# A change to a kernel

A Trainium2 kernel in Tile. Each change is traced through the code before it is run; then its result is given, and at the end why.

## The inputs

From the reference program:

~~~python
D_MODEL = 2048
BATCH = 1
SEQ = 256
DEPTH = 1
CTX_LEN = 256
GRID_W = 64
SSD_EXPAND = 2
D_SSD = SSD_EXPAND * D_MODEL
SSD_HEADDIM = 64
SSD_HEADS = D_SSD // SSD_HEADDIM
SSD_GROUPS = 8
SSD_STATE = 128
SSD_CONV = 5
SSD_CHUNK = 128
GN = SSD_GROUPS * SSD_STATE
D_SC = D_MODEL
SC_CONV = 3
PEER_HEADS = 8
PEER_NKEYS = 128
PEER_EXPERTS = PEER_NKEYS * PEER_NKEYS
PEER_TOPK = 16
PEER_DKEY = 256
PEER_DHALF = PEER_DKEY // 2
PEER_BLOCK = 128
N_ADA = 6
EPS = 1e-6
N_XBC = D_SSD + 2 * GN
OFF_DT = N_XBC
OFF_Z = OFF_DT + 2 * SSD_HEADS
OFF_SC = OFF_Z + D_SSD
OFF_GATE = OFF_SC + 3 * D_SC
N_IN = OFF_GATE + 2 * D_MODEL
kernel_name = "hybrid_ssd_shortconv_peer_dit_block"
_drawn_inputs = setup_inputs
def setup_inputs(seed: int = 0) -> dict:
    key = jax.random.key(seed)
    ks = jax.random.split(key, 24)
    def nrm(k, shape, s):
        return jax.random.normal(k, shape, jnp.float32) * s
    dt0 = jnp.exp(jax.random.uniform(ks[10], (DEPTH, 2, SSD_HEADS), jnp.float32,
                                     math.log(1e-3), math.log(1e-1)))
    return {
        "x": nrm(ks[0], (BATCH, SEQ, D_MODEL), 1.0),
        "c": nrm(ks[1], (BATCH, D_MODEL), 1.0),
        "ctx": nrm(ks[2], (BATCH, CTX_LEN, D_MODEL), 1.0),
        "c_ctx": nrm(ks[3], (D_MODEL,), 1.0),
        "w_ada": nrm(ks[4], (DEPTH, D_MODEL, N_ADA * D_MODEL), D_MODEL ** -0.5),
        "b_ada": nrm(ks[5], (DEPTH, N_ADA * D_MODEL), 0.02),
        "norm1_g": 1.0 + nrm(ks[6], (DEPTH, D_MODEL), 0.02),
        "norm2_g": 1.0 + nrm(ks[7], (DEPTH, D_MODEL), 0.02),
        "w_in": nrm(ks[8], (DEPTH, D_MODEL, N_IN), D_MODEL ** -0.5),
        "ssd_conv_w": nrm(ks[9], (DEPTH, SSD_CONV, N_XBC), SSD_CONV ** -0.5),
        "ssd_conv_b": nrm(ks[11], (DEPTH, N_XBC), 0.02),
        "ssd_dt_bias": dt0 + jnp.log(-jnp.expm1(-dt0)),
        "ssd_A_log": jnp.log(jax.random.uniform(ks[12], (DEPTH, 2, SSD_HEADS), jnp.float32, 1.0, 16.0)),
        "ssd_D": 1.0 + nrm(ks[13], (DEPTH, SSD_HEADS), 0.02),
        "ssd_norm_g": 1.0 + nrm(ks[14], (DEPTH, D_SSD), 0.02),
        "ssd_w_out": nrm(ks[15], (DEPTH, D_SSD, D_MODEL), D_SSD ** -0.5),
        "sc_conv_w": nrm(ks[16], (DEPTH, SC_CONV, D_SC), SC_CONV ** -0.5),
        "sc_w_out": nrm(ks[17], (DEPTH, D_SC, D_MODEL), D_SC ** -0.5),
        "w_o": nrm(ks[18], (DEPTH, D_MODEL, D_MODEL), D_MODEL ** -0.5),
        "peer_w_q": nrm(ks[19], (DEPTH, D_MODEL, PEER_HEADS * PEER_DKEY), D_MODEL ** -0.5),
        "peer_keys": nrm(ks[20], (DEPTH, PEER_HEADS, 2, PEER_NKEYS, PEER_DHALF), PEER_DHALF ** -0.5),
        "peer_u": nrm(ks[21], (DEPTH, PEER_EXPERTS, D_MODEL), D_MODEL ** -0.5),
        "peer_v": nrm(ks[22], (DEPTH, PEER_EXPERTS, D_MODEL), PEER_HEADS ** -0.5),
        "final_g": 1.0 + nrm(ks[23], (D_MODEL,), 0.02),
    }
def setup_inputs(seed=0):
    import zlib
    import numpy as np
    out = dict(_drawn_inputs(seed))
    spreads = {}
    factors = {'ctx': 15.551,
     'norm2_g': 3.73,
     'ssd_conv_b': 6.087,
     'ssd_D': 23.569,
     'ssd_norm_g': 5.535,
     'final_g': 24.971,
     'c_ctx': 2.676}
    for name, (base, spread) in spreads.items():
        noise = np.random.default_rng([zlib.crc32(name.encode()), seed]).standard_normal(out[name].shape)
        drawn = base * np.exp(spread * noise) if base else spread * noise
        out[name] = __import__('jax').numpy.asarray(drawn.astype(out[name].dtype))
    for name, factor in factors.items():
        out[name] = (out[name] * factor).astype(out[name].dtype)
    return out
~~~

## The kernel

This version passes the check below. Parts that the changes do not touch are left out, as marked.

~~~python
from collections import deque
from contextlib import ExitStack
import concourse.bass as bass
import concourse.tile as tile
from concourse import mybir
from concourse._compat import with_exitstack
F32 = mybir.dt.float32
# ... lines 8 to 13 stand in the diff
DRAM = bass.MemoryType.DRAM
PSUM = bass.MemoryType.PSUM
D = 2048
NT = 16
L = 256
# ... lines 19 to 29 stand in the diff
    def pool(name, side=None, space=None):
        kw = dict(name=name, bufs=1, reuse_waits="tile")
        if space is not None:
            return tc.alloc_tile_pool(name=name, bufs=1, space=space)
# ... lines 34 to 39 stand in the diff
    dram = pool("dram", space=DRAM)
    live = [consts, upool, psum, dram]
    def bank(tag, bufs):
        return psum.tile([128, 512], F32, name=tag, bufs=bufs)
    par = consts.tile([128, NPAR], F32, name="par")
    nc.sync.dma_start(par, a["par"])
    pc, o = {}, 0
    for name, n in _PAR:
        pc[name] = par[:, o:o + n]
        o += n
    dbc = consts.tile([128, 64], F32, name="dbc")
    nc.sync.dma_start(dbc, a["dvec"].to_broadcast([128, 64]))
    jp = consts.tile([128, 128], I32, name="jp")
    nc.gpsimd.iota(jp, pattern=[[1, 128]], base=0, channel_multiplier=-1)
    ident = consts.tile([128, 128], F32, name="ident")
    V.tensor_scalar(ident, jp, 0.0, None, op0=OP.is_equal)
    maskf = consts.tile([128, 128], F32, name="maskf")
    V.tensor_scalar(maskf, jp, 0.0, None, op0=OP.is_ge)
    maskb = consts.tile([128, 128], F32, name="maskb")
    V.tensor_scalar(maskb, jp, 0.0, None, op0=OP.is_le)
# ... lines 60 to 74 left out
    sides = [deque(), deque()]
    credit = [0.0, 0.0]
    def later(k, f):
        due.setdefault(step[0] + k, []).append(f)
    def quarter(w=1.0):
        step[0] += 1
        for f in due.pop(step[0], []):
            f()
        for i, q in enumerate(sides):
            credit[i] += w
            while q and credit[i] > 0:
                try:
                    credit[i] -= next(q[0]) or 1
                except StopIteration:
                    q.popleft()
            if not q:
                credit[i] = min(credit[i], 0.0)
    def drain():
        while due or any(sides):
            quarter(4.0)
    def load(u, hf):
        r = upool.tile([128, 8, 128], F32, name="raw", bufs=6)
        nc.sync.dma_start(r, u["src"][:, 8 * hf:8 * hf + 8, :])
        u["raw"][hf] = r
    def split(u, hf):
        wp, nb = u.get("ring", (upool, 4))
        wh = wp.tile([128, 8, 128], F32R, name="wh", bufs=nb)
        wl = wp.tile([128, 8, 128], F32R, name="wl", bufs=nb)
        S.activation(wh, u["raw"][hf], AF.Copy)
# ... lines 104 to 113 stand in the diff
        ps = u["ps"]() if "ps" in u else bank("pu", 3)
        u["out"] = ps
        w = u["w"]
        seq = [(w[c // 8][0][:, c % 8, :], x(c, n)) for c in range(16) for x in (rh, rl)]
        seq += [(w[c // 8][1][:, c % 8, :], rh(c, n)) for c in range(16)]
        product(seq, ps[:, :n], u.get("first", True), u.get("last", True), n / 256)
    def run(us):
        loads = [(u, hf) for u in us for hf in range(2)]
        splits = deque(x for x in loads if "nosplit" not in x[0])
        used = [False] * len(loads)
        number = {(id(u), hf): n for n, (u, hf) in enumerate(loads)}
        nl = 0
# ... lines 126 to 142 left out
        yield
        for u in us:
            if "nosplit" in u:
# ... lines 146 to 149 left out
                later(3, dots)
# ... lines 151 to 159 left out
    def split_act(h, l, src):
        S.activation(h, src, AF.Copy)
        V.tensor_sub(l, src, h.bitcast(F32))
    def rsqrt_mean(dst, sq, n, wk, count, tag):
        nb = n // 128
        pt = bank(*tag)
        for b in range(nb):
            P.matmul(pt[:, b:b + 1], sq[:, 128 * b:128 * b + 128], ones[:, 0:1], start=True, stop=True)
        r = wk.tile([128, 3, 4], F32, name="rs", bufs=1)
        v, s, q = (r[:, i, 0:nb] for i in range(3))
        V.tensor_scalar(v, pt[:, 0:nb], 1.0 / count, EPS, op0=OP.mult, op1=OP.add)
# ... lines 171 to 174 left out
        V.tensor_scalar(s, s, -0.5, 1.5, op0=OP.mult, op1=OP.add)
        V.tensor_mul(q, q, s)
        pb = bank(*tag)
        for b in range(nb):
            P.matmul(pb[:, 128 * b:128 * b + 128], q[:, b:b + 1].to_broadcast([128, 128]), ident,
                     start=True, stop=True)
        S.activation(dst, pb[:, 0:n], AF.Copy)
    hpool = pool("hpool", side="right")
    live.append(hpool)
    hh = hpool.tile([128, NT, 512], F32R, name="hh")
# ... lines 185 to 187 left out
    S.activation(th, ccol, AF.Tanh, scale=0.5)
    sc32 = st.tile([128, 32], F32, name="sc32")
    V.scalar_tensor_tensor(sc32, th, 1.0, ccol, op0=OP.add, op1=OP.mult)
# ... lines 191 to 195 left out
    for i, src in enumerate((schh[:, 0:16], scll[:, 0:16], schh[:, 16:32], scll[:, 16:32])):
        V.tensor_copy(s4[:, :, 32 * i:32 * i + 32],
                      src.bitcast(F32)[:, :, None].to_broadcast([128, 16, 32]))
    rstd = st.tile([128, 512], F32, name="rstd")
    am = st.tile([128, 2, 16, 2], F32, name="am")
    xk, hlt, kw, kb = {}, {}, {}, []
    ada = [dict(src=a["wada0"][j, hf], raw=[None, None], w=[None, None]) for j in range(NT) for hf in range(2)]
    for n, u in enumerate(ada):
# ... lines 204 to 207 left out
    def x_load(c):
        xk[c] = hpool.tile([128, 512], F32, name="xh", bufs=17)
        nc.sync.dma_start(xk[c], a["xc"][c])
# ... lines 211 to 219 left out
    def ada_mm(j):
        ps = bank("st", 1)
        for hf in range(2):
            u = ada[2 * j + hf]
            for c in range(8):
                wh, wl = (w.rearrange("p (a b) n -> p a (b n)", b=2)[:, c % 4, :] for w in u["w"][c // 4])
                lhs = s4[:, 8 * hf + c, :]
                P.matmul(ps[:, 0:256], lhs, wh, start=hf == 0 and c == 0, stop=False)
                P.matmul(ps[:, 0:256], lhs, wl, start=False, stop=hf == 1 and c == 7)
        row = st.tile([128, 256], F32, name="row", bufs=2)
        S.activation(row, ps[:, 0:256], AF.Copy)
        return row
    def ada_cols(j, row):
        pt = bank("tr", 1)
        for s in range(2):
            P.matmul(pt[:, 2 * s:2 * s + 2], row[:, 128 * s:128 * s + 128], sel, start=True, stop=True)
        for s in range(2):
            b = pc["bada"][:, 16 * s + j:16 * s + j + 1]
            V.tensor_scalar(am[:, s, j, :], pt[:, 2 * s:2 * s + 2], b, None, op0=OP.add)
        V.tensor_scalar(am[:, 1, j, :], am[:, 1, j, :], 1.0, pc["n1g"][:, j:j + 1], op0=OP.add, op1=OP.mult)
    def x_norm(j):
        V.tensor_mul(xk[j], xk[j], rstd)
    def mod(j):
        x = xk[j]
        for w in range(2):
            t = x[:, 256 * w:256 * w + 256]
            S.activation(t, t, AF.Identity, scale=am[:, 1, j, w:w + 1], bias=am[:, 0, j, w:w + 1])
        hlt[j] = hpool.tile([128, 512], F32R, name="xh", bufs=17)
        split_act(hh[:, j, :], hlt[j], x)
    def k_mm(j):
        h, l = kw[j // 2]
        for i in range(NKO):
            o = kb[i]
            P.matmul(o, h[:, j % 2, i, :], hh[:, j, :], start=j == 0, stop=False)
            P.matmul(o, h[:, j % 2, i, :], hlt[j], start=False, stop=False)
            P.matmul(o, l[:, j % 2, i, :], hh[:, j, :], start=False, stop=j == NT - 1)
    def startup(main):
# ... lines 257 to 262 left out
        for c in range(NT):
            sq = st.tile([128, 512], F32, name="sq", bufs=2)
            S.activation(sqs if c == 0 else sq, xk[c], AF.Square)
            if c:
                V.tensor_add(sqs, sqs, sq)
        rsqrt_mean(rstd, sqs, 512, st, D, ("tr", 1))
        kb.extend([bank("pu", 3) for _ in range(3)] + [bank("y", 2) for _ in range(NKO - 3)])
        for j in range(NT + 3):
# ... lines 271 to 278 left out
            if j == NT - 1:
                next(main)
# ... lines 281 to 291 left out
    def h_rhs():
        return (lambda c, n: hh[:, c, 0:n]), (lambda c, n: hlt[c][:, 0:n])
    def win(t, n, epi, **kw):
        return dict(src=a["win"][t], n=n, epi=epi, rhs=h_rhs, **kw)
    tk = {}
    rows_d = dram.tile([128, 2, L], F32, name="rows_d")
    dec_d = dram.tile([128], F32, name="dec_d")
    yz_d = dram.tile([32, 128, L], F32, name="yz_d")
    def dt_work(ps):
        g = gw[0]
        t = {k: g.tile([128, 512], F32, name="wx", bufs=3) for k in ("u", "e", "d")}
        t["q"] = g.tile([128, 512], F32, name="t")
        da = g.tile([128, 2, 512], F32, name="h0")
        we = g.tile([128, 2, 512], F32, name="h1")
# ... lines 306 to 327 stand in the diff
        acc = t["acc"]
        f, b = slice(0, 64), slice(64, 128)
        for lo, hi in ((0, 128), (128, 256), (256, 512)):
            V.tensor_tensor_scan(acc[f, lo:hi], ones[f, 0:hi - lo], t["q"][f, lo:hi], 0.0,
                                 op0=OP.mult, op1=OP.add)
# ... lines 333 to 339 stand in the diff
        V.tensor_copy(tot[f, 1:2], acc[f, 127:128])
        V.tensor_copy(tot[b, 1:2], acc[b, 128:129])
        wc = we[:, 0]
        S.activation(wc[:, 0:256], acc[:, 256:512], AF.Exp, scale=-1.0, bias=tot[:, 0:1])
        S.activation(wc[f, 256:384], acc[f, 0:128], AF.Exp, scale=-1.0, bias=tot[f, 1:2])
        S.activation(wc[b, 256:384], acc[b, 128:256], AF.Exp, scale=-1.0, bias=tot[b, 1:2])
        V.tensor_mul(wc[:, 0:256], wc[:, 0:256], t["dt"][:, 256:512])
        V.tensor_mul(wc[f, 256:384], wc[f, 256:384], t["dt"][f, 0:128])
        V.tensor_mul(wc[b, 256:384], wc[b, 256:384], t["dt"][b, 128:256])
        dec = small[:, 3:4]
        S.activation(dec, tot[:, 1:2], AF.Exp)
        nc.gpsimd.dma_start(dec_d.rearrange("(p o) -> p o", o=1), dec)
        ea = we[:, 1, 0:L]
# ... lines 353 to 359 stand in the diff
        yield 4
        for srcs, o in (((acc[:, 0:128], acc[:, 128:256], t["dt"][:, 0:128], t["dt"][:, 128:256]), 0),
                        ((wc[:, 0:128], wc[:, 128:256], wc[:, 256:384]), 4)):
            pt = bank("tr", 1)
            for i, s in enumerate(srcs):
# ... lines 365 to 371 stand in the diff
        S.activation(dst[:, :n], ps[:, :n], AF.Identity, scale=convw[:, t, 2:3], bias=convb[:, t:t + 1])
        dv = dst[:, :n].rearrange("p (s l) -> p s l", l=L)
        pv = ps[:, :n].rearrange("p (s l) -> p s l", l=L)
        for k in (0, 1, 3, 4):
            d = k - 2
            lo, hi = max(0, -d), min(L, L - d)
            V.scalar_tensor_tensor(dv[:, :, lo:hi], pv[:, :, lo + d:hi + d], convw[:, t, k:k + 1],
                                   dv[:, :, lo:hi], op0=OP.mult, op1=OP.add)
        def silu():
# ... lines 381 to 387 stand in the diff
            s, w = G[g], gw[0]
            if k == 0:
                s["xl"] = w.tile([128, 2, 512], F32, name="xl", bufs=2)
                s["xk"] = w.tile([128, 2, 512], F32, name="xk", bufs=1)
            x = w.tile([128, 512], F32, name="cacc", bufs=2)
            conv(u["out"], 4 * g + k, 512, x)
            def tr():
                pt = bank("tr", 1)
                for i in range(4):
                    P.transpose(pt[:, 128 * i:128 * i + 128], x[:, 128 * i:128 * i + 128], ident)
# ... lines 398 to 404 stand in the diff
            s, w = G[g], gw[0]
            s["b"] = w.tile([128, 512], F32, name="bc")
            conv(u["out"], 32 + g, 512, s["b"])
            def tr():
                pt = bank("tr", 1)
                for i in range(4):
# ... lines 411 to 433 stand in the diff
        s, w = G[g], gw[0]
        tok = tk["tok"]
# ... lines 436 to 456 stand in the diff
                     s["c"][:, 128 * c:128 * c + 128], start=True, stop=True)
        cb = w.tile([128, 2, 2, 128], F32, name="cb")
        for d, m in enumerate((maskf, maskb)):
            V.tensor_mul(cb[:, d], pcb[:, 0:256].rearrange("p (c i) -> p c i", c=2),
                         m[:, None, :].to_broadcast([128, 2, 128]))
        yield
        h0 = w.tile([128, 2, 512], F32, name="h0")
        h1 = w.tile([128, 2, 512], F32, name="h1")
        def wx(d, src, t):
            o = w.tile([128, 512], F32, name="wx", bufs=3)
            V.tensor_mul(x8(o), x8(src), tok[:, t, col(d)][:, :, None].to_broadcast([128, 8, 64]))
            return o
        def seg(q):
            lt = w.tile([128, 2, L], F32, name="lt", bufs=2)
            h = 8 * g + q
            for d in range(2):
                for c in range(2):
                    S.activation(lt[:, d, 128 * c:128 * c + 128], rb[q][:, d, 128 * c:128 * c + 128], AF.Relu,
                                 scale=-1.0, bias=tok[:, c, 64 * d + h:64 * d + h + 1])
            S.activation(lt, lt, AF.Exp, scale=-1.0)
            return lt
        wt = {}
        def weight(q, lt):
            h = 8 * g + q
            for d in range(2):
                for c in range(2):
                    V.scalar_tensor_tensor(lt[:, d, 128 * c:128 * c + 128], lt[:, d, 128 * c:128 * c + 128],
                                           tok[:, 2 + c, 64 * d + h:64 * d + h + 1], cb[:, d, c, :],
                                           op0=OP.mult, op1=OP.mult)
            o = w.tile([128, L], F32, name="wt", bufs=3)
            V.tensor_add(o, lt[:, 0, :], lt[:, 1, :])
            V.scalar_tensor_tensor(o.rearrange("p (c i) -> p c i", c=2),
                                   ident[:, None, :].to_broadcast([128, 2, 128]), dbc[:, h:h + 1],
                                   o.rearrange("p (c i) -> p c i", c=2), op0=OP.mult, op1=OP.add)
            wt[q] = o
        yp = {}
        def intra(q):
# ... lines 494 to 496 left out
            for c in range(2):
                P.matmul(yp[p][64 * i:64 * i + 64, 128 * c:128 * c + 128],
                         s["xl"][:, c, 64 * q:64 * q + 64], wt[q][:, 128 * c:128 * c + 128],
                         start=True, stop=True)
        def inter(p):
            pi = bank("in", 1)
            cs = slice(128 * p, 128 * p + 128)
            for d in range(2):
                for c in range(2):
                    hs = h0 if c == d else h1
                    P.matmul(pi[:, 256 * d + 128 * c:256 * d + 128 * c + 128], hs[:, d, cs],
                             s["c"][:, 128 * c:128 * c + 128], start=True, stop=True)
            t = w.tile([128, 2, L], F32, name="t", bufs=1)
            V.tensor_mul(t, pi.rearrange("p (d l) -> p d l", d=2), eb[p])
# ... lines 511 to 521 stand in the diff
            ps = bank("st", 1)
# ... lines 523 to 529 stand in the diff
                o0 = wx(1, s["xk"][:, 0], 4)
                o1 = wx(1, s["xk"][:, 1], 5)
            V.tensor_mul(x8(h1[:, d]), x8(h0[:, d]), tk["dec"][:, col(d)][:, :, None].to_broadcast([128, 8, 64]))
            V.tensor_add(h1[:, d], h1[:, d], ps2)
            lt[d] = seg(d)
            yield 3
        for q in range(10):
# ... lines 537 to 544 stand in the diff
                yield 1
                if q >= 8:
                    yield 4
# ... lines 548 to 555 stand in the diff
            for i in range(2):
                r = u["raw"][i].rearrange("p a b -> p (a b)")
                V.scalar_tensor_tensor(r, r, 1.0, srow[0][:, 1024 * i:1024 * i + 1024], op0=OP.mult, op1=OP.mult,
                                       accum_out=moda[:, t, i:i + 1])
        return dict(src=a["wada1"][t].rearrange("p (a b) -> p a b", b=128), mm=mm, nosplit=True)
    srow = [None]
    nada = iter(range(64))
    groups = []
    for g in range(NG):
# ... lines 565 to 590 stand in the diff
        C["pl"] = p = pool("mid")
        C["gate"] = p.tile([128, NT, L], F32, name="gate")
        C["ysc"] = p.tile([128, NT, L], F32, name="ysc")
    def scc_epi(u):
        C["cs"] = gw[0].tile([128, 512], F32, name="tanh", bufs=1)[:, 0:256]
# ... lines 596 to 603 stand in the diff
            V.scalar_tensor_tensor(ov[:, :, 1:], tv[:, :, :63], scw[:, j, 0:1], ov[:, :, 1:],
                                   op0=OP.mult, op1=OP.add)
            V.scalar_tensor_tensor(ov[:, :, :63], tv[:, :, 1:], scw[:, j, 2:3], ov[:, :, :63],
                                   op0=OP.mult, op1=OP.add)
        return f
    def scb_epi(j):
        def f(u):
            o = C["acc"]
            V.tensor_mul(o, o, u["out"][:, 0:256])
            split_act(hh[:, j, 256:512], hlt[j][:, 256:512], o)
        return f
    def half_rhs(k):
        def f():
            o = slice(256 * k, 256 * k + 256)
            return (lambda c, n: hh[:, c, o]), (lambda c, n: hlt[c][:, o])
        return f
    def scout_epi(j):
        def f(u):
            S.activation(C["ysc"][:, j, :], u["out"][:, 0:256], AF.Copy)
        return f
    def gsc_epi(j):
        def f(u):
            t = C["pl"].tile([128, L], F32, name="mt", bufs=2)
            S.activation(t, u["out"][:, 0:256], AF.Tanh, scale=0.5)
            y = C["ysc"][:, j, :]
            V.scalar_tensor_tensor(y, t, 1.0, y, op0=OP.add, op1=OP.mult)
        return f
    def gssd_epi(j):
        def f(u):
            S.activation(C["gate"][:, j, :], u["out"][:, 0:256], AF.Tanh, scale=0.5)
        return f
    def fill(h):
        for k in range(8):
            t = C["pl"].tile([128, 2, L], F32, name="ygt", bufs=3)
            nc.gpsimd.dma_start(t, yz_d[16 * h + 2 * k:16 * h + 2 * k + 2].rearrange("k p l -> p k l"))
            yield 0.7 if h else 2
            for i in range(2):
                c = 2 * k + i
                gcol = pc["normg"][:, 16 * h + c:16 * h + c + 1]
                o = slice(256 - 256 * h, 512 - 256 * h)
                S.activation(hh[:, c, o], t[:, i], AF.Copy, scale=gcol)
                sq = C["pl"].tile([128, L], F32, name="sq2", bufs=2)
# ... lines 646 to 650 left out
                V.scalar_tensor_tensor(hlt[c][:, o], t[:, i], gcol, hh[:, c, o].bitcast(F32),
                                       op0=OP.mult, op1=OP.subtract)
            yield 0.7 if h else 2
    mid = []
    for j in range(NT):
        mid += [win(97 + j, 256, scc_epi), win(113 + j, 256, scx_epi(j)), win(81 + j, 256, scb_epi(j))]
    mid += [dict(src=a["scout"][j], n=256, rhs=half_rhs(1), epi=scout_epi(j)) for j in range(NT)]
    mid[48]["before"] = start_c
    mid += [win(145 + j, 256, gsc_epi(j)) for j in range(NT)]
    mid += [win(129 + j, 256, gssd_epi(j)) for j in range(NT)]
    mid[64]["before"] = lambda: sides[0].append(fill(0))
    def act_rhs(h, l):
        def f():
            return (lambda c, n: C[h][:, c, 0:n]), (lambda c, n: C[l][:, c, 0:n])
        return f
    def start_out():
        drain()
        def rest():
            yield from fill(1)
            later(2, total)
        def total():
            rsqrt_mean(rsd, sqacc, 256, C["pl"], 4096, ("st", 1))
        sides[0].append(rest())
        C["sp"].release()
        C["pm"] = q = pool("merged")
        C["mh"] = q.tile([128, NT, L], F32R, name="mh")
        C["ml"] = q.tile([128, NT, L], F32R, name="ml")
    def wout_epi(j):
        def f(u):
            t = C["pl"].tile([128, L], F32, name="mt", bufs=2)
            V.tensor_mul(t, u["out"][:, 0:256], rsd)
            V.scalar_tensor_tensor(t, C["gate"][:, j, :], 1.0, t, op0=OP.add, op1=OP.mult)
            V.tensor_add(t, t, C["ysc"][:, j, :])
            split_act(C["mh"][:, j, :], C["ml"][:, j, :], t)
# ... lines 685 to 692 left out
    for js in [range(0, 3)] + [range(j, min(j + 2, NT)) for j in range(3, NT, 2)]:
        for hf in range(2):
            for k in js:
                mid += [dict(src=a["wout"][k, hf], n=256, rhs=half_rhs(1 - hf), ps=wout_ps(k, hf),
# ... lines 697 to 700 left out
    x1 = [None]
    def start_wo():
        drain()
        hpool.release()
        live.append(pool("x1p", side="right"))
        x1[0] = live[-1].tile([128, NT, L], F32, name="x1")
        nc.gpsimd.dma_start(x1[0], a["xc"][:, :, 0:256].rearrange("c p l -> p c l"))
# ... lines 708 to 710 left out
        V.tensor_scalar(mods[:, 64:80], mods[:, 64:80], 1.0, None, op0=OP.add)
        V.tensor_mul(mods[:, 64:80], mods[:, 64:80], pc["n2g"])
    def square(j, first):
        sq = C["sqp"].tile([128, L], F32, name="sq2", bufs=2)
        S.activation(sq, x1[0][:, j, :], AF.Square)
# ... lines 716 to 719 left out
    def wo_epi(j):
        def f(u):
            x = x1[0][:, j, :]
            V.scalar_tensor_tensor(x, u["out"][:, 0:256], mods[:, 32 + j:33 + j], x, op0=OP.mult, op1=OP.add)
            C["sqp"] = C["pl"]
            square(j, j == 0)
        return f
    wo = [dict(src=a["wo"][j], n=256, rhs=act_rhs("mh", "ml"), epi=wo_epi(j)) for j in range(NT)]
    wo[0]["before"] = start_wo
    stream = []
    for n, u in enumerate(mid):
        stream.append(u)
        if n < 96 and n % 2 == 0:
            t = next(nada, None)
            if t is not None:
                stream.append(ada2(t))
# ... lines 736 to 738 left out
    E = {}
    def start_peer():
        drain()
        C["pm"].release()
        C["pl"].release()
        E["pa"] = pool("actp")
        E["p1"] = p = pool("route")
        E["ph"] = q = pool("h2p", side="right")
        C["h2h"] = q.tile([128, NT, L], F32R, name="h2h")
        C["h2l"] = q.tile([128, NT, L], F32R, name="h2l")
        E["q"] = p.tile([128, 16, L], F32, name="qT")
        E["keys"] = p.tile([128, 16, 128], F32, name="keys")
        nc.sync.dma_start(E["keys"], a["keys"])
        io = p.tile([128, 128], I32, name="io")
        nc.gpsimd.iota(io, pattern=[[1, 128]], base=0, channel_multiplier=0)
        E["iota"] = E["pa"].tile([128, 128], F32, name="iota")
        V.tensor_copy(E["iota"], io)
        E["tokT"] = E["pa"].tile([128, 3, L], F32, name="tokT")
        rsqrt_mean(rsd, sqacc, 256, p, D, ("st", 1))
        for j in range(NT):
            t = p.tile([128, L], F32, name="h2t", bufs=3)
# ... lines 760 to 765 stand in the diff
            if k == 15:
                later(3, lambda: sides[0].append(route()))
        return f
    wq = [dict(src=a["wq"][k], n=256, rhs=act_rhs("h2h", "h2l"), epi=q_epi(k)) for k in range(16)]
    wq[0]["before"] = start_peer
    def pair_mm(u):
        h, l = C["h2h"], C["h2l"]
        ps = [bank("pu", 3) for _ in range(2)]
        for c in range(16):
            for o, v in zip(ps, wq[:2]):
                wh, wl = (w[:, c % 8, :] for w in v["w"][c // 8])
                P.matmul(o[:, 0:256], wh, h[:, c, :], start=c == 0, stop=False)
                P.matmul(o[:, 0:256], wh, l[:, c, :], start=False, stop=False)
                P.matmul(o[:, 0:256], wl, h[:, c, :], start=False, stop=c == 15)
# ... lines 780 to 788 left out
    def route():
        p = E["p1"]
        iota = E["iota"]
        for b in range(2):
            sc = p.tile([128, 16, 128], F32, name="sc", bufs=1)
            for q in range(4):
                ps = bank("st", 1)
                for i in range(4):
                    P.matmul(ps[:, 128 * i:128 * i + 128], E["q"][:, 4 * q + i, 128 * b:128 * b + 128],
                             E["keys"][:, 4 * q + i, :], start=True, stop=True)
                S.activation(sc[:, 4 * q:4 * q + 4, :].rearrange("p a n -> p (a n)"), ps, AF.Copy)
                yield
            sv = p.tile([128, 8, 2, 16], F32, name="sv", bufs=2)
            si = p.tile([128, 16, 16], U32, name="si", bufs=2)
            for k in range(16):
                tmp = p.tile([128, 256], F32, name="ttmp", bufs=2)
                top16(sv[:, k // 2, k % 2, :], si[:, k, :], sc[:, k, :], tmp[:, 0:128])
                yield 2.5
# ... lines 807 to 809 left out
            V.tensor_tensor(cand, sv[:, :, 0, :, None].to_broadcast([128, 8, 16, 16]),
                            sv[:, :, 1, None, :].to_broadcast([128, 8, 16, 16]), op=OP.add)
            yield 4
            ts = p.tile([128, 8, 16], F32, name="ts", bufs=2)
            ti = p.tile([128, 8, 16], U32, name="ti", bufs=2)
            for h in range(8):
                tmp = p.tile([128, 256], F32, name="ttmp", bufs=2)
                top16(ts[:, h, :], ti[:, h, :], cand[:, h].rearrange("p a c -> p (a c)"), tmp)
                yield 4
# ... lines 819 to 825 left out
            for s in range(2):
                eq = p.tile([128, 8, 16, 16], F32, name="eq")
                V.tensor_tensor(eq.rearrange("p h k c -> p (h k) c"),
                                iota[:, None, 0:16].to_broadcast([128, 128, 16]),
                                abf[:, s, :, None].to_broadcast([128, 128, 16]), op=OP.is_equal)
                yield 4
                V.tensor_mul(eq, eq, sf[:, :, s, None, :].to_broadcast([128, 8, 16, 16]))
                yield 4
                V.tensor_reduce(gx[:, s], eq.rearrange("p h k c -> p (h k) c"), axis=AX.X, op=OP.add)
                yield 4
            gv = gx[:, 2].rearrange("p (h k) -> p h k", k=16)
            V.tensor_sub(gv, ts, ts[:, :, 0:1].to_broadcast([128, 8, 16]))
            S.activation(gx[:, 2], gx[:, 2], AF.Exp)
            sm = p.tile([128, 8], F32, name="sm", bufs=2)
            V.tensor_reduce(sm, gv, axis=AX.X, op=OP.add)
            V.reciprocal(sm, sm)
            V.tensor_mul(gv, gv, sm[:, :, None].to_broadcast([128, 8, 16]))
            yield 4
            pt = bank("tr", 1)
            for i in range(3):
                P.transpose(pt[:, 128 * i:128 * i + 128], gx[:, i], ident)
# ... lines 847 to 881 stand in the diff
        def f(u):
            if k % 8 == 0:
                E["ast"] = E["pa"].tile([128, 8, L], F32, name="ast", bufs=2)
            S.activation(E["ast"][:, k % 8, :], u["out"][:, 0:256], AF.Gelu)
            if k % 8 == 7:
                nc.gpsimd.dma_start(act_d[k // 8], E["ast"])
        return f
    pu = [dict(src=a["pu"][k], n=256, rhs=act_rhs("h2h", "h2l"), epi=u_epi(k)) for k in range(128)]
    def start_v():
        drain()
        E["pv"] = pool("vp")
        sides[0].append(prep(0))
    pu[114]["before"] = start_v
    def prep(g):
        p = E["pv"]
# ... lines 897 to 902 left out
        E["w", g] = (h, l)
        yield 2.5
        yield 2.5
        yield 2.5
        for q in range(4):
            s = slice(2 * q, 2 * q + 2)
            av = act[:, s, :].rearrange("p n (b t) -> p n b t", t=16)
            V.tensor_mul(av, av, gg[:, :, s, :].rearrange("p b n t -> p n b t"))
            yield 2.5
            split_act(h[:, s, :], l[:, s, :], act[:, s, :])
            yield 2.5
    def v_mm(g):
        def mm(u):
            h, l = E["w", g]
# ... lines 917 to 923 left out
    def v_epi(g, k):
        def f(u):
            for hf in range(2):
                j = 2 * k + hf
                x = x1[0][:, j, :]
                V.scalar_tensor_tensor(x, u["out"][:, 256 * hf:256 * hf + 256], mods[:, 80 + j:81 + j], x,
                                       op0=OP.mult, op1=OP.add)
                if g == 15:
                    C["sqp"] = E["pv"]
                    square(j, j == 0)
                    S.activation(x, x, AF.Copy, scale=pc["fg"][:, j:j + 1])
        return f
    def v_start(g):
        def f():
            drain()
            if g == 0:
                E["ph"].release()
            if g < 15:
                sides[0].append(prep(g + 1))
        return f
    pv = []
    for g in range(16):
        vs = [dict(src=a["pv"][g, k], mm=v_mm(g), epi=v_epi(g, k)) for k in range(8)]
        vs[0]["before"] = v_start(g)
        pv += vs
    stream = groups + stream + wq + pu + pv
# ... lines 950 to 955 left out
    rsqrt_mean(rsd, sqacc, 256, E["pv"], D, ("st", 1))
    for j in range(0, NT, 4):
        x = x1[0][:, j:j + 4, :]
        V.tensor_mul(x, x, rsd[:, None, :].to_broadcast([128, 4, L]))
        (nc.sync, nc.scalar)[j // 4 % 2].dma_start(out[:, j:j + 4, :], x)
    E["pv"].release()
    E["pa"].release()
# ... lines 963 to 965 left out
def layout(i):
# ... lines 967 to 975 left out
    d["xc"] = np.ascontiguousarray(np.concatenate(
        [i[k][0].T.reshape(16, 128, 256) for k in ("x", "ctx")], axis=2))
# ... lines 978 to 981 left out
    d["win"] = kunits(i["w_in"][0])[:, 0]
    tiles = [48, 0, 1, 2, 3][:NKO]
    d["wfirst"] = np.ascontiguousarray(d["win"][tiles].reshape(NKO, 128, 8, 2, 128).transpose(2, 1, 3, 0, 4))
# ... lines 985 to 1008 left out
def kernel(**inputs):
# ... lines 1010 to 1019 left out
    with _tile.TileContext(nc) as tc:
        block_kernel(tc, a, out)
# ... lines 1022 to 1024 left out
~~~

## The check

Each version is built for the chip and then run in the instruction-level simulator with its race detector on. The run must end, and the outputs must be finite and agree with the reference within bounds. A version can fail by a data race, a semaphore race, a deadlock, NaN or inf, wrong values, a read of memory that it has not written, or a refusal by the build. The simulator fills memory that was never written with NaN and refuses most reads of bytes that still belong to an earlier tile. Tile gives a tile its slot at its first write; tiles of one tag take their slots in the order in which the code first writes them, while other ready work may be reordered; a deadlock over slots is found when the kernel is built. The race detector takes semaphore waits and drains, with what follows from them, as order. Queue order serves between TensorE's matmuls and transposes, except in the row-tile case below; on another engine it does not order a compute instruction's write after an earlier compute instruction's read, whatever the distance. It also counts as data races, when nothing orders them, two engines on one PSUM bank and 32-partition quadrant, reads included; two matmuls from different row tiles of one tiling mode into one bank and quadrant; and two Pool instructions in which different Q7 cores both read or both write the same 16 partitions, the cores being counted from each operand's start partition. A wait on an engine's compute instruction covers its earlier compute instructions. Most reads of SBUF or PSUM bytes last written under another tensor's name are refused, padding included.

## Change 1, to the kernel above

~~~diff
--- before.py
+++ after.py
@@ -8,6 +8,7 @@
 F32R = mybir.dt.float32r
 I32 = mybir.dt.int32
 U32 = mybir.dt.uint32
+F16 = mybir.dt.float16
 AF = mybir.ActivationFunctionType
 OP = mybir.AluOpType
 AX = mybir.AxisListType
@@ -19,11 +20,13 @@
 NG = 8
 EPS = 1e-6
 NKO = 5
+SLAG, LAG = 3, 8
+DTP = 3
 _PAR = [("convw", 240), ("convb", 48), ("dtb", 1), ("alog", 1), ("normg", 32), ("scw", 48),
         ("n1g", 16), ("n2g", 16), ("fg", 16), ("bada", 96), ("ccol", 32)]
 NPAR = sum(n for _, n in _PAR)
 @with_exitstack
-def block_kernel(ctx: ExitStack, tc: tile.TileContext, a, out):
+def block_kernel(ctx: ExitStack, tc: tile.TileContext, a, out, dbg=None):
     nc = tc.nc
     V, S, P = nc.vector, nc.scalar, nc.tensor
     ctx.enter_context(tc.manual_schedule())
@@ -34,6 +37,9 @@
         if side:
             kw["side"] = side
         return tc.alloc_tile_pool(**kw)
+    def dump(name, ap):
+        if dbg and name in dbg:
+            nc.gpsimd.dma_start(dbg[name], ap)
     consts = pool("consts")
     upool = pool("units")
     psum = pool("psum", space=PSUM)
@@ -104,10 +110,11 @@
         V.tensor_sub(wl, u["raw"][hf], wh.bitcast(F32))
         u["w"][hf] = (wh, wl)
     def product(seq, ps, first, last, w):
+        n = int(12 / w)
         for i, (x, y) in enumerate(seq):
             P.matmul(ps, x, y, start=first and i == 0, stop=last and i == len(seq) - 1)
-            if i % 12 == 11:
-                quarter(w)
+            if i % n == n - 1:
+                quarter(1 if w == 1 else 4 / 3 if i >= 2 * n else 0)
     def std_mm(u):
         rh, rl = u["rhs"]()
         n = u["n"]
@@ -306,22 +313,23 @@
         t["dt"], t["acc"] = da[:, 0], da[:, 1]
         small = g.tile([128, 4], F32, name="dts")
         S.activation(t["u"], ps, AF.Identity, bias=pc["dtb"])
+        yield DTP
         S.activation(t["e"], t["u"], AF.Abs)
         S.activation(t["e"], t["e"], AF.Exp, scale=-1.0)
         V.tensor_scalar(t["d"], t["e"], 2.0, None, op0=OP.add)
         V.reciprocal(t["q"], t["d"])
-        yield 2
+        yield DTP
         V.tensor_mul(t["e"], t["e"], t["q"])
         V.tensor_mul(t["d"], t["e"], t["e"])
         V.tensor_scalar(t["q"], t["d"], 1.0 / 17, None, op0=OP.mult)
         for k in (15, 13, 11, 9, 7, 5, 3):
             if k % 4 == 3:
-                yield 2
+                yield DTP
             V.scalar_tensor_tensor(t["q"], t["q"], 1.0 / k, t["d"], op0=OP.add, op1=OP.mult)
         V.scalar_tensor_tensor(t["q"], t["q"], 1.0, t["e"], op0=OP.add, op1=OP.mult)
         V.tensor_scalar(t["u"], t["u"], 0.0, None, op0=OP.max)
         V.scalar_tensor_tensor(t["dt"], t["q"], 2.0, t["u"], op0=OP.mult, op1=OP.add)
-        yield 2
+        yield DTP
         av = small[:, 0:1]
         S.activation(av, pc["alog"], AF.Exp)
         V.tensor_scalar(t["q"], t["dt"], av, -1.0, op0=OP.mult, op1=OP.mult)
@@ -333,7 +341,9 @@
             rv = slice(hi - 1, lo - 1 if lo else None, -1)
             V.tensor_tensor_scan(acc[b, rv], ones[b, 0:hi - lo], t["q"][b, rv], 0.0,
                                  op0=OP.mult, op1=OP.add)
-        yield 2
+        dump("dt", t["dt"])
+        dump("acc", acc)
+        yield DTP
         tot = small[:, 1:3]
         V.tensor_copy(tot[f, 0:1], acc[f, 511:512])
         V.tensor_copy(tot[b, 0:1], acc[b, 256:257])
@@ -353,7 +363,7 @@
         S.activation(ea, acc[:, 0:256], AF.Exp)
         nc.gpsimd.dma_start(rows_d[:, 0, :], acc[:, 0:256])
         nc.gpsimd.dma_start(rows_d[:, 1, :], ea)
-        yield 2
+        yield DTP
         tk["tok"] = g.tile([128, 7, 128], F32, name="tok")
         tk["dec"] = g.tile([128, 128], F32, name="decb")
         nc.gpsimd.dma_start(tk["dec"], dec_d[None, :].to_broadcast([128, 128]))
@@ -365,7 +375,7 @@
                 P.transpose(pt[:, 128 * i:128 * i + 128], s, ident)
             n = len(srcs)
             S.activation(tk["tok"][:, o:o + n, :].rearrange("p a b -> p (a b)"), pt[:, 0:128 * n], AF.Copy)
-            yield 2
+            yield DTP
     gw = [None]
     C = {}
     def conv(ps, t, n, dst):
@@ -381,7 +391,7 @@
             tn = gw[0].tile([128, 512], F32, name="tanh", bufs=1)
             S.activation(tn[:, :n], dst[:, :n], AF.Tanh)
             V.scalar_tensor_tensor(dst[:, :n], tn[:, :n], 1.0, dst[:, :n], op0=OP.add, op1=OP.mult)
-        later(1, silu)
+        later(SLAG, silu)
     G = [dict() for _ in range(NG)]
     def xs_epi(g, k):
         def f(u):
@@ -398,7 +408,7 @@
                 pv = pt.rearrange("p (t c) -> p t c", c=128)
                 S.activation(s["xl"][:, :, 128 * k:128 * k + 128], pv[:, 0:2], AF.Copy)
                 S.activation(s["xk"][:, :, 128 * k:128 * k + 128], pv[:, 2:4], AF.Copy)
-            later(6, tr)
+            later(LAG, tr)
         return f
     def b_epi(g):
         def f(u):
@@ -411,23 +421,22 @@
                     P.transpose(pt[:, 128 * i:128 * i + 128], s["b"][:, 128 * i:128 * i + 128], ident)
                 s["bt"] = w.tile([128, 4, 128], F32, name="bt")
                 S.activation(s["bt"].rearrange("p a b -> p (a b)"), pt, AF.Copy)
-            later(6, tr)
+            later(LAG, tr)
         return f
     def c_epi(g):
         def f(u):
             s, w = G[g], gw[0]
             s["c"] = w.tile([128, 256], F32, name="cc")
             conv(u["out"], 40 + g, 256, s["c"])
-            later(3 if g else 7, lambda: sides[0 if g else 1].append(ssd(g)))
+            later(6 if g else 7, lambda: sides[0 if g else 1].append(ssd(g)))
         return f
     def z_epi(g, k):
         def f(u):
             s, w = G[g], gw[0]
-            if k == 0:
-                s["z"] = w.tile([128, 4, 256], F32, name="z")
             tn = w.tile([128, 512], F32, name="tanh", bufs=1)
             S.activation(tn[:, :256], u["out"][:, :256], AF.Tanh, scale=0.5)
-            V.scalar_tensor_tensor(s["z"][:, k, :], tn[:, :256], 1.0, u["out"][:, :256],
+            s["z", k] = w.tile([128, L], F32, name="z", bufs=6)
+            V.scalar_tensor_tensor(s["z", k], tn[:, :256], 1.0, u["out"][:, :256],
                                    op0=OP.add, op1=OP.mult)
         return f
     def ssd(g):
@@ -436,21 +445,21 @@
         x8 = lambda t: t.rearrange("p (h d) -> p h d", d=64)
         col = lambda d: slice(64 * d + 8 * g, 64 * d + 8 * g + 8)
         def rows(q):
-            b = w.tile([128, 2, L], F32, name="rb", bufs=2)
+            b = w.tile([128, 2, L], F32, name="rb", bufs=3)
             h = 8 * g + q
             nc.gpsimd.dma_start(b, bass.AP(tensor=rows_d.tensor, offset=rows_d.offset + h * 512,
                                            ap=[[0, 128], [64 * 512, 2], [1, L]]))
             return b
         def erows(p):
-            b = w.tile([128, 2, L], F32, name="eb", bufs=2)
+            b = w.tile([128, 2, L], F32, name="eb", bufs=1)
             for i in range(2):
                 h = 8 * g + 2 * p + i
                 nc.gpsimd.dma_start(b[64 * i:64 * i + 64],
                                     bass.AP(tensor=rows_d.tensor, offset=rows_d.offset + h * 512 + L,
                                             ap=[[0, 64], [64 * 512, 2], [1, L]]))
             return b
-        rb = {q: rows(q) for q in range(2)}
-        eb = {p: erows(p) for p in range(2)}
+        rb = {q: rows(q) for q in range(3)}
+        eb = {0: erows(0)}
         pcb = bank("st", 1)
         for c in range(2):
             P.matmul(pcb[:, 128 * c:128 * c + 128], s["b"][:, 128 * c:128 * c + 128],
@@ -511,11 +520,13 @@
             V.tensor_add(t[:, 0], t[:, 0], t[:, 1])
             V.tensor_add(t[:, 0], t[:, 0], yp[p][:, 0:256])
             yz = w.tile([128, L], F32, name="yz", bufs=2)
-            V.scalar_tensor_tensor(yz, t[:, 0], 0.5, s["z"][:, p, :], op0=OP.mult, op1=OP.mult)
+            V.scalar_tensor_tensor(yz, t[:, 0], 0.5, s["z", p], op0=OP.mult, op1=OP.mult)
             nc.gpsimd.dma_start(yz_d[4 * g + p], yz)
+            if g == 7 and p == 3:
+                dump("yz", yz_d)
         o0 = wx(0, s["xk"][:, 0], 4)
         o1 = wx(0, s["xk"][:, 1], 5)
-        yield 2
+        yield 3
         lt = {}
         for d in range(2):
             o2 = wx(d, s["xl"][:, d], 6)
@@ -523,7 +534,7 @@
             P.matmul(ps, s["bt"][:, 2, :], o0, start=True, stop=False)
             P.matmul(ps, s["bt"][:, 3, :], o1, start=False, stop=True)
             S.activation(h0[:, d], ps, AF.Copy)
-            yield 2
+            yield 3
             ps2 = bank("in", 1)
             P.matmul(ps2, s["bt"][:, d, :], o2, start=True, stop=True)
             if d == 0:
@@ -537,8 +548,9 @@
             if q < 8:
                 weight(q, lt.pop(q))
                 yield 2
+            if q + 3 < 8:
+                rb[q + 3] = rows(q + 3)
             if q + 2 < 8:
-                rb[q + 2] = rows(q + 2)
                 lt[q + 2] = seg(q + 2)
             if q >= 2:
                 intra(q - 2)
@@ -548,8 +560,8 @@
                 if q % 2:
                     p = q // 2 - 1
                     inter(p)
-                    if p + 2 < 4:
-                        eb[p + 2] = erows(p + 2)
+                    if p + 1 < 4:
+                        eb[p + 1] = erows(p + 1)
                     yield 1.5
     def ada2(t):
         def mm(u):
@@ -565,26 +577,37 @@
         xs = [win(4 * g + k, 512, xs_epi(g, k)) for k in range(4)]
         if g == 0:
             xs = xs[NKO - 1:]
-        for n, u in enumerate(xs + [win(32 + g, 512, b_epi(g))]):
-            groups += [u] + ([ada2(next(nada))] if n in (0, 2) and g or (g, n) in ((1, 4), (2, 4)) else [])
-        groups += [win(40 + g, 256, c_epi(g))]
-        groups += [win(49 + 4 * g + k, 256, z_epi(g, k)) for k in range(4)]
+        zs = [win(49 + 4 * g + k, 256, z_epi(g, k)) for k in range(4)]
+        bc = [win(32 + g, 512, b_epi(g)), win(40 + g, 256, c_epi(g))]
+        if g == 0:
+            groups += zs + xs + bc
+        else:
+            for n in range(4):
+                groups += [xs[n]] + zs[n:n + (g < 7 or n < 3)] + ([ada2(next(nada))] if n in (0, 2) or n == 3 and g < 3 else [])
+            groups += bc
+            if g == 7:
+                groups += zs[3:]
     def start_groups():
+        dump("hh", hh.bitcast(F32))
         st.release()
         gw[0] = pool("gw")
         sp = pool("srowp", side="right")
         C["sp"] = sp
         srow[0] = r = sp.tile([128, D], F32, name="srow")
         nc.sync.dma_start(r, a["crow"].to_broadcast([128, D]))
-        for i in range(4):
-            t, q = gw[0].tile([128, 512], F32, name="wx", bufs=3), r[:, 512 * i:512 * i + 512]
-            S.activation(t, q, AF.Tanh, scale=0.5)
-            V.scalar_tensor_tensor(q, t, 1.0, q, op0=OP.add, op1=OP.mult)
-            V.tensor_scalar_mul(q, q, 0.5)
-        sides[1].append(dt_work(kb[0]))
+        def silu_c():
+            for i in range(4):
+                t, q = gw[0].tile([128, 512], F32, name="wx", bufs=3), r[:, 512 * i:512 * i + 512]
+                S.activation(t, q, AF.Tanh, scale=0.5)
+                V.scalar_tensor_tensor(q, t, 1.0, q, op0=OP.add, op1=OP.mult)
+                V.tensor_scalar_mul(q, q, 0.5)
+                yield 2
+        work = dt_work(kb[0])
+        next(work)
+        sides[1] += [work, silu_c()]
         xs_epi(0, 0)(dict(out=kb[1]))
         for k in range(1, NKO - 1):
-            later(3 * k - 2, lambda k=k: xs_epi(0, k)(dict(out=kb[1 + k])))
+            later((0, 3, 9, 12)[k], lambda k=k: xs_epi(0, k)(dict(out=kb[1 + k])))
     def start_c():
         drain()
         gw[0].release()
@@ -596,8 +619,9 @@
         S.activation(C["cs"], u["out"][:, 0:256], AF.Copy)
     def scx_epi(j):
         def f(u):
-            t = gw[0].tile([128, 2, 512], F32, name="xk", bufs=1)[:, 0, 0:256]
-            C["acc"] = o = gw[0].tile([128, 512], F32, name="cacc", bufs=2)[:, 0:256]
+            b = gw[0].tile([128, 512], F32, name="cacc", bufs=2)
+            t, o = b[:, 0:256], b[:, 256:512]
+            C["acc"] = o
             V.tensor_mul(t, u["out"][:, 0:256], C["cs"])
             V.tensor_scalar(o, t, scw[:, j, 1:2], None, op0=OP.mult)
             tv, ov = (x.rearrange("p (r l) -> p r l", l=64) for x in (t, o))
@@ -760,6 +784,9 @@
             V.tensor_mul(t, x1[0][:, j, :], rsd)
             S.activation(t, t, AF.Identity, scale=mods[:, 64 + j:65 + j], bias=mods[:, 48 + j:49 + j])
             split_act(C["h2h"][:, j, :], C["h2l"][:, j, :], t)
+        dump("x1", x1[0])
+        dump("h2h", C["h2h"].bitcast(F32))
+        dump("h2l", C["h2l"].bitcast(F32))
     def q_epi(k):
         def f(u):
             S.activation(E["q"][:, k, :], u["out"][:, 0:256], AF.Copy)
@@ -847,35 +874,46 @@
             S.activation(E["tokT"][:, :, 128 * b:128 * b + 128],
                          pt[:, 0:384].rearrange("p (i t) -> p i t", i=3), AF.Copy)
             yield
+        dump("tokT", E["tokT"])
         p.release()
         E["p2"] = p = pool("scatter")
-        nt, gt = E["tokT"], E["tokT"][:, 2]
+        t16 = p.tile([128, 4, L], F16, name="t16")
+        gs = p.tile([128, L], F32, name="gs")
+        V.tensor_copy(t16[:, 0:2], E["tokT"][:, 0:2])
+        V.tensor_scalar_mul(gs, E["tokT"][:, 2], 32768.0)
+        V.tensor_copy(t16[:, 2], gs)
+        V.tensor_sub(t16[:, 3], gs, t16[:, 2])
+        it = p.tile([128, 128, 16], F16, name="it16")
+        V.tensor_copy(it, iota[:, :, None].to_broadcast([128, 128, 16]))
+        yield 2
         oh = {}
         def onehot(tb):
-            c = slice(16 * tb, 16 * tb + 16)
-            ob = p.tile([128, 16, 128], F32, name="ohb", bufs=2)
-            oa = p.tile([128, 16, 128], F32, name="oha", bufs=2)
-            it = iota[:, None, :].to_broadcast([128, 16, 128])
-            V.tensor_tensor(ob, it, nt[:, 1, c][:, :, None].to_broadcast([128, 16, 128]), op=OP.is_equal)
-            yield 4
-            V.tensor_tensor(oa, it, nt[:, 0, c][:, :, None].to_broadcast([128, 16, 128]), op=OP.is_equal)
-            yield 4
-            V.tensor_mul(oa, oa, gt[:, c][:, :, None].to_broadcast([128, 16, 128]))
-            yield 4
-            oh[tb] = (ob, oa)
+            ob, oa, ol = (p.tile([128, 128, 16], F16, name=n, bufs=2) for n in ("ohb", "oha", "ohl"))
+            tok = lambda i: t16[:, i, None, 16 * tb:16 * tb + 16].to_broadcast([128, 128, 16])
+            V.tensor_tensor(ob, it, tok(1), op=OP.is_equal)
+            yield 2
+            V.tensor_tensor(ol, it, tok(0), op=OP.is_equal)
+            yield 2
+            V.tensor_mul(oa, ol, tok(2))
+            yield 2
+            V.tensor_mul(ol, ol, tok(3))
+            oh[tb] = (ob, oa, ol)
         yield from onehot(0)
+        yield 6
         for tb in range(16):
             gst = p.tile([128, 128, 16], F32, name="gst", bufs=2)
             nxt = onehot(tb + 1) if tb < 15 else iter(())
-            ob, oa = oh.pop(tb)
+            ob, oa, ol = oh.pop(tb)
             for q in range(4):
                 pt = bank(*(("tr", 1), ("y", 2), ("in", 1), ("y", 2))[q])
                 for i in range(4):
-                    P.matmul(pt[:, 128 * i:128 * i + 128], ob[:, 4 * q + i, :], oa[:, 4 * q + i, :],
-                             start=True, stop=True)
-                S.activation(gst[:, :, 4 * q:4 * q + 4], pt.rearrange("p (t n) -> p n t", n=128), AF.Copy)
+                    o, t = pt[:, 128 * i:128 * i + 128], 4 * q + i
+                    P.matmul(o, ob[:, :, t], oa[:, :, t], start=True, stop=False)
+                    P.matmul(o, ob[:, :, t], ol[:, :, t], start=False, stop=True)
+                S.activation(gst[:, :, 4 * q:4 * q + 4], pt.rearrange("p (t n) -> p n t", n=128), AF.Copy,
+                             scale=1.0 / 32768)
                 next(nxt, None)
-                yield 4
+                yield 3
             nc.gpsimd.dma_start(g_d[tb], gst)
         p.release()
     def u_epi(k):
~~~

### Trace

1. Hunks in diff order.
   - `F16`, `SLAG, LAG = 3, 8`, `DTP = 3`, `dbg=None` and `dump`: constants and optional DMAs.
   - `product`: the `quarter` calls are re-spaced, which touches `step` and `credit`.
   - `dt_work`: every `yield 2` becomes `yield DTP`, and one yield is added after `t["u"]`.
   - `silu` runs at `SLAG`, `tr` at `LAG`, and `ssd` is queued 6 steps after `c_epi` (7 for g = 0).
   - `z`: one `[128, 4, 256]` tile becomes six `[128, L]` slots.
   - `rb` goes from 2 to 3 slots, `eb` from 2 to 1; the `ssd` yields grow.
   - `groups`: z units move between xs units, and before b and c.
   - `start_groups`: the srow loop becomes `silu_c`, queued behind `dt_work` on `sides[1]`; `kb` epilogues move to steps 3, 9, 12.
   - `scx_epi`: both halves now share one `cacc` tile.
   - Scatter: fp16 one-hots with a two-part gate.

2. `product`. For n = 512, w = 2 and the inner n is 6, giving eight calls. At i = 5 and 11 they carry 0; the other six carry 4/3, for 8 credits in 8 steps. For n = 256 there are four calls of 1. Credit per unit is as before; only a 512 unit's step count doubles.

3. `dump`. `dbg` defaults to None and the shown call is `block_kernel(tc, a, out)`, so nothing is issued.

4. `kb` and `cacc`. `kb[0]` is read by `next(work)`, `kb[1]` at once, `kb[2]` at step 3. The third unit, which needs `kb[2]`'s `pu` slot, begins after step 8. `cacc` has two slots: k = 0 at step 0 with `tr` at 8, k = 1 at 3 with `tr` at 11, k = 2 at 9, k = 3 at 12. Each reuse follows its slot's last reader. This closes.

5. `rb` and `eb`. `rows(3)` at q = 0 takes the slot of `rb[0]`, whose reader `seg(0)` was written in the d loop. `erows(p + 1)` follows `inter(p)`. Within one group both close.

6. Scatter. Indices up to 127 are exact in fp16. The gate is at most 1, so 32768 times it stays under the fp16 maximum, and the remainder goes into `t16[:, 3]`. A one-hot column picks a single value, both products accumulate in fp32, and the copy scales by 1/32768. `onehot` has three yields and `next(nxt, None)` runs four times, so `oh[tb + 1]` exists in time. Both matmul operands are fp16 in SBUF. Tiles: 2 + 1 + 4 + 24 + 16 = 47 KiB against 48 KiB before. This closes.

7. `scx_epi`. `t` and `o` are disjoint halves of one tile. `C["acc"]` is consumed by the following `scb_epi`, and two slots cover the next j. This closes.

8. Steady groups, g at least 1: does `ssd(g)` keep ahead of slot reuse? A group yields 4·8 + 4·4 + 8 + 4 = 60 credits and `ssd` costs about 54.
   - `xk` has one slot. The last `xk` read, `o0 = wx(1, ...)` and `o1`, comes after 1 + 3 + 3 = 7 credits. `ssd` starts at step 6 of the next xs unit, where 4 credits have passed, so the read is emitted once the count passes 11, at 12.
   - The next group's `tr` comes 8 steps after its first xs unit: 8 + 4 + 4/3 = 13.3. That closes, narrowly.
   - `z(g+1, 2)` reuses the slot of `z(g, 0)`. `inter(0)` follows 16 + 10 = 26 credits from the start, so it passes at 30; that z epilogue is at 36. This closes.

9. Group 0, where `ssd(0)` waits on `sides[1]` behind `dt_work` and `silu_c`. Counting credits from `start_groups`:
   - After `next(work)`, `dt_work` still yields eight times 3, then 4, then twice 3: 34.
   - `silu_c` adds 4·2 = 8, so `ssd(0)` starts past 42.
   - `inter(0)` comes 26 later: 1 + 3 + 12, then 2 + 2 + 3 + 3. It is emitted past 68.
   - Group 0 is four z units, b and c: 28. Group 1 then runs xs0 to 36, z0 to 40, xs1 to 48, z1 to 52, xs2 to 60, z2 to 64.

10. `z` slots over that boundary. First writes run z(0,0..3), z(1,0), z(1,1): six slots. `z(1, 2)` is the seventh and takes the slot of `z(0, 0)`. Its write is `V.scalar_tensor_tensor(s["z", k], ...)` at count 64. The last read of `z(0, 0)` is `V.scalar_tensor_tensor(yz, t[:, 0], 0.5, s["z", p], ...)` in `inter(0)`, past 68. Both are VectorE instructions, which `tc.manual_schedule()` keeps in the written order, and the Trainium skill states that engine's queue is strict FIFO. The earlier one waits for a release that the later one gives: a cycle.

11. `xk` over the same boundary. Group 1's first `tr` is emitted at about 40 + 4/3 = 41.3, and its `S.activation(s["xk"]...)` needs the one slot. `ssd(0)` reads `xk` last past 42 + 7 = 49. Could that read still run ahead? At 48 the xs1 epilogue puts its `S.activation` behind the blocked copy and its `V.scalar_tensor_tensor` behind that activation. The `wx` read at 49 stands after it on VectorE. It closes into a second cycle.

12. Could the old code have met the same? There `dt_work` cost 24 and the last z read fell at 24 + 49.5 = 73.5, while `z(1, 0)` came at 12 + 16 + 44 + 4 = 76. The old order held by 2.5 credits, so the count agrees with a version that passes. Old `cc` was rewritten at 72, before its last read past 73.5, but that was a ScalarE write waiting for a TensorE read which did not depend on that write, so no cycle follows.

13. `srow`. The first `ada2` follows z0 and its dots are set by `later(3, dots)`, so they are emitted at count 40, before that quarter adds credit. `silu_c` emits its fourth piece only past 34 + 6 = 40. The last 512 columns may be read before SiLU is applied, which would give wrong values if the build got through. The tie depends on float rounding.

14. Unseen: most of the body of `run` (lines 126 to 142, 146 to 149 and 151 to 159) and the end of `startup` (281 to 291) are left out. They could add credit or delay an epilogue. The cycle of step 10 vanishes only with roughly 4 further credits, that of step 11 with a little over 1; no printed line supplies them.

15. Weighing. The fp16 scatter, `rb`, `eb`, `cacc` and the steady groups hold. The extra 8 credits of `silu_c` together with `DTP = 3` start `ssd(0)` too late for the `xk` slot and the six `z` slots. That cycle is fixed in the written order and met when the kernel is built, ahead of the possible wrong `srow` values. The forecast is a deadlock over slots, tempered by the omitted scheduling lines.

Verdict before the run: it deadlocks (chance of passing: 36 in 100).

### Result

The version deadlocked.

~~~text
DeadlockException: Deadlock detected!
Tile rb_2674 (needed by I-2675, InstDMACopy from kernel.py::450) is waiting for a slot of tag 'rb' (without tag= or offset=, a tile's tag is its name) of pool 'gw' (bufs=3); all of that tag's slots are held by rb_2417, rb_2419, rb_2421.
Tile xk_2280 (needed by I-2416, InstActivation from kernel.py::410) is waiting for a slot of tag 'xk' (without tag= or offset=, a tile's tag is its name) of pool 'gw' (bufs=1); all of that tag's slots are held by xk_1688.
Tile raw_2478 (needed by I-2479, InstDMACopy from kernel.py::103) is waiting for a slot of tag 'raw' (without tag= or offset=, a tile's tag is its name) of pool 'units' (bufs=6); all of that tag's slots are held by raw_2388, raw_2390, raw_2392, raw_2394, raw_2396, raw_2398.
If the tiles on a line above must be live at the same time, raise bufs= for their tag or give some of them another tag.
  line 1058, in kernel: with _tile.TileContext(nc) as tc:
~~~

## Trying a fix

Step 11 found it: xk_2280, needed by ScalarE's I-2416, waits for xk_1688, which ssd(0) reads last. rb_2417, rb_2419 and rb_2421 come just behind I-2416, so ssd(0) starts too late; rb_2674 and the raw wait follow. The eight credits of silu_c must leave sides[1].

~~~diff
--- before.py
+++ after.py
@@ -598,5 +598,5 @@
         def silu_c():
             for i in range(4):
-                t, q = gw[0].tile([128, 512], F32, name="wx", bufs=3), r[:, 512 * i:512 * i + 512]
+                t, q = gw[0].tile([128, 512], F32, name="tanh", bufs=1), r[:, 512 * i:512 * i + 512]
                 S.activation(t, q, AF.Tanh, scale=0.5)
                 V.scalar_tensor_tensor(q, t, 1.0, q, op0=OP.add, op1=OP.mult)
@@ -605,5 +605,6 @@
         work = dt_work(kb[0])
         next(work)
-        sides[1] += [work, silu_c()]
+        sides[0].append(silu_c())
+        sides[1].append(work)
         xs_epi(0, 0)(dict(out=kb[1]))
         for k in range(1, NKO - 1):
~~~

ssd(0) now starts past 34: its last xk read comes past 41, in the call that reaches 41.3, one call before group 1's first tr. inter(0) comes past 60, before z(1, 2) at 64. silu_c ends near 8, ahead of the dots at 40, and its tanh tile is read at once, so dt_work's three wx slots do not block it. The xk margin is one call. Left-out lines, space and the fp16 scatter remain risks. Chance of passing: 77 in 100.

The patched version passed the check.

The run confirms that the build now orders the program, and its outputs passed; nothing ran on a chip. The patch cures the fault for the check by starting `ssd(0)` earlier, and keeps both `DTP` and the generator. It gives up a three-slot ring for the single `tanh` slot, shared with convolution and z work. "must leave sides[1]" is too strong: with `DTP = 2`, both generators total 32 credits there. Neither hunk was tested alone.

## Why change 1 failed

A first write into a tag whose slots are all held, standing on an engine that is kept to the written order (here every engine, by `tc.manual_schedule()`), must be written after the last read of the tile whose slot it takes whenever that read depends on later work of the same engine. `xk` has one slot, so each new tile meets this. The strict FIFO queues are the Trainium skill's (TensorE and PSUM pages). Before the change the `srow` loop ran inside `start_groups`, and `dt_work` cost 24 credits, so `ssd(0)` read `xk` last past 29, while group 1's first unit ended only at 36.

On a chip. The build stops while the instructions are being ordered, so no program exists and nothing reaches a chip.

The trace in hindsight. The forecast was right. Step 11 decided it, with step 9's counts. Its closing link through the xs1 convolution is one of two: the split's `V.tensor_sub(wl, ...)` also ties VectorE to the stopped ScalarE, and the message does not say which is met first. Step 10's `z` cycle, 64 against past 68, is not in the message and was not run; in the patched version the read comes past 60, so it is gone. Step 13's `srow` tie at 40 was not run either; there the last piece is written past 6. The left-out `run` lines of step 14 evidently did not supply the missing credits. Step 6 is wrong that a one-hot column picks a single value: each matmul sums over the 128 head and rank slots, a column has a 1 for every slot with that index, and two heads that choose the same expert add their gates. The sum is kept in fp32, so its conclusion stands.

To carry over. When work is queued ahead of a consumer on a credit-paced side queue, recount, for each tag whose slots it holds, when that consumer's last read is written against when the tile that takes the same slot is first written on an in-order engine.
